# A change to a kernel

A Trainium2 kernel in Tile. Each change is traced through the code before it is run; then its result is given, and at the end why.

## The inputs

From the reference program:

~~~python
D_MODEL = 2048
BATCH = 1
SEQ = 512
DEPTH = 1
CHUNK = 64
MEM_TOKENS = 256
NORM_EPS = 1e-6
GDN_HEAD_DIM = 128
GDN_WIDTH = D_MODEL // 2
GDN_HEADS = GDN_WIDTH // GDN_HEAD_DIM
GDN_CONV = 4
GDN_COLS = 4 * GDN_WIDTH + 2 * GDN_HEADS
RWKV_HEAD_DIM = 64
RWKV_WIDTH = D_MODEL - GDN_WIDTH
RWKV_HEADS = RWKV_WIDTH // RWKV_HEAD_DIM
RWKV_DECAY_RANK = 64
RWKV_AAA_RANK = 64
RWKV_GATE_RANK = 160
RWKV_GN_EPS = 64e-5
RWKV_COLS = 3 * RWKV_WIDTH + RWKV_DECAY_RANK + RWKV_AAA_RANK + RWKV_GATE_RANK
IN_PROJ_COLS = GDN_COLS + RWKV_COLS
XA_HEADS = 4
XA_HEAD_DIM = D_MODEL // XA_HEADS
D_FF = 4 * D_MODEL
kernel_name = "hybrid_gdn_rwkv7_xattn_block"
~~~

The reference program's inputs, by name, type and shape:

~~~text
x: float32 [1, 512, 2048]
mem: float32 [1, 256, 2048]
norm_mix: float32 [1, 2048]
w_in: float32 [1, 2048, 7472]
gdn_conv_w: float32 [1, 4, 3072]
gdn_A_log: float32 [1, 8]
gdn_dt_bias: float32 [1, 8]
gdn_norm_w: float32 [1, 128]
rwkv_mu: float32 [1, 3360]
rwkv_w0: float32 [1, 1024]
rwkv_w2: float32 [1, 64, 1024]
rwkv_a0: float32 [1, 1024]
rwkv_a2: float32 [1, 64, 1024]
rwkv_g2: float32 [1, 160, 1024]
rwkv_k_k: float32 [1, 1024]
rwkv_k_a: float32 [1, 1024]
rwkv_r_k: float32 [1, 16, 64]
rwkv_ln_w: float32 [1, 1024]
rwkv_ln_b: float32 [1, 1024]
w_out: float32 [1, 2048, 2048]
norm_xattn: float32 [1, 2048]
norm_mem: float32 [1, 2048]
xattn_wq: float32 [1, 2048, 2048]
xattn_wk: float32 [1, 2048, 2048]
xattn_wv: float32 [1, 2048, 2048]
xattn_wo: float32 [1, 2048, 2048]
norm_mlp: float32 [1, 2048]
mlp_w_up: float32 [1, 2048, 8192]
mlp_w_down: float32 [1, 8192, 2048]
norm_final: float32 [2048]
~~~

## The kernel

This version passes the check below. Parts that the changes do not touch are left out, as marked.

~~~python
import math
from contextlib import ExitStack
import numpy as np
import concourse.bass as bass
import concourse.tile as tile
from concourse import mybir
F32 = mybir.dt.float32
F32R = mybir.dt.float32r
AF = mybir.ActivationFunctionType
ALU = mybir.AluOpType
AX = mybir.AxisListType
PSUM = bass.MemoryType.PSUM
DRAM = bass.MemoryType.DRAM
P = 128
T = 512
# ... lines 16 to 22 left out
for _n, _w in (("ident", 128), ("ones", 128), ("mA", 128),
               ("lv64", 2 * 64), ("cen", 64), ("sneg", 128), ("mbias", 128),
# ... lines 25 to 37 left out
def constants():
# ... lines 39 to 54 left out
    put("cen", np.tile(np.eye(64) - 1.0 / 64, (2, 1)))
# ... lines 56 to 59 left out
def build(tc, I, out):
    nc = tc.nc
    V, S, GP, PE = nc.vector, nc.scalar, nc.gpsimd, nc.tensor
# ... lines 63 to 66 left out
    pw = es.enter_context(tc.tile_pool(name="pw", bufs=1))
    pa = es.enter_context(tc.tile_pool(name="pa", bufs=1))
# ... lines 69 to 93 left out
    def psb(nm, tag="mx", bufs=2):
        return tile_of(ps, [P, 512], F32, tag, nm, bufs)
    def mm(o, l, r, start=True, stop=True):
        PE.matmul(o, l, r, start=start, stop=stop)
# ... lines 98 to 100 left out
    def split(src, hi, lo, gain=None):
        if gain is None:
            S.copy(hi, src)
# ... lines 104 to 110 left out
    def wraw():
        wcnt[0] += 1
        return tile_of(pw, [P, 1024], F32, "wraw", f"wraw{wcnt[0]}", NWR)
    def wsplit():
        scnt[0] += 1
        return (tile_of(pw, [P, 1024], F32R, "whi", f"whi_{scnt[0]}", NWS),
                tile_of(pw, [P, 1024], F32R, "wlo", f"wlo_{scnt[0]}", NWS))
# ... lines 118 to 123 left out
    def gemm(pt, wsrc, nk, hi, lo):
        for h in range(nk // 8):
            wh, wl = wload(wsrc[:, h * 1024:(h + 1) * 1024] if nk > 8 else wsrc)
            for kk in range(8):
                k = h * 8 + kk
                sl = slice(kk * P, (kk + 1) * P)
                mm(pt, wh[:, sl], hi[k], start=(k == 0), stop=False)
                mm(pt, wh[:, sl], lo[k], start=False, stop=False)
                mm(pt, wl[:, sl], hi[k], start=False, stop=(k == nk - 1))
    clock = dict.fromkeys(("PE", "DVE", "ACT", "POOL", "SP"), 0.0)
    landed, seen, slot, holder, turns = {}, {}, {}, {}, {}
    state = {"table": "", "dma": 0.0, "shape": None}
    CROSS = 150.0
    def tile_of(pool, shape, dt, tag, nm, bufs):
        t = pool.tile(shape, dt, tag=tag, name=nm, bufs=bufs)
        turns[tag] = turns.get(tag, -1) + 1
        slot[t.tensor.name] = (tag, turns[tag] % bufs)
        holder[tag, turns[tag] % bufs] = t.tensor.name
        return t
    def where(a):
        n = a.tensor.name
        k = slot.get(n, n)
        assert holder.get(k, n) == n, (n, holder[k])
        return k
    class Lane:
        def __init__(self, eng, key, wait=0.0, margin=0.0):
            self.eng, self.key, self.slack = eng, key, (wait, margin)
        def __getattr__(self, nm):
            def op(*a, **k):
                aps = [x for x in list(a) + [k[n] for n in sorted(k) if n != "out"] if isinstance(x, bass.AP)]
                out = k["out"] if "out" in k else aps.pop(0)
                return self.key, nm, getattr(self.eng, nm), a, k, out, aps, self.slack
            return op
    SL, SM = Lane(nc.sync, "SP", wait=6000.0), Lane(nc.sync, "SP", margin=2500.0)
    DV, AC, GS, TE, SY = (Lane(e, k) for e, k in ((V, "DVE"), (S, "ACT"), (GP, "POOL"), (PE, "PE"), (nc.sync, "SP")))
    def cost(op):
        eng, nm, _, a, k, out, ins, _ = op
        n = out.free_size()
        if eng == "PE":
            l = ins[0]
            if l.dtype == F32R:
                return n * 0.417 + (13.3 if state["shape"] is None else 120.0)
            sh = (l.partition_size(), l.free_size())
            sw = 0 if state["shape"] == sh or sh == (128, 128) else 100
# ... lines 168 to 174 stand in the diff
                return 60 + 0.3 * n
            if nm == "tensor_scalar":
                return 210 + 0.45 * n
            if nm == "tensor_tensor_scan":
                return 90 + 2.2 * n
            return 190 + 1.05 * n if nm == "scalar_tensor_tensor" else 154 + 1.05 * n
        if eng == "ACT":
            need = {AF.Tanh: "e", AF.Ln: "l", AF.Exp: "e"}.get(a[2] if len(a) > 2 else None)
            return (140 + 0.885 * n + 80 * sum(isinstance(x, bass.AP) for x in k.values())
                    + (40 if len(a) > 2 else 0) + (1283 if need and need != state["table"] else 0))
        if eng == "POOL":
            return 116 + 0.75 * n if nm == "memset" else 235 + 2.3 * n
        return 100.0
    def start(op):
        eng, out = op[0], where(op[5])
        t = clock[eng]
        for b, log in [(where(i), landed) for i in op[6]] + [(out, landed), (out, seen)]:
            x, by = log.get(b, (0.0, eng))
            if eng == "SP" and by == "DMA" and b == out and log is landed:
                continue
            t = max(t, x + op[7][0] + (0.0 if by == eng else CROSS))
        return t
    def issue(op):
        eng, nm, f, a, k, out, ins, slack = op
        t = start(op)
        d = cost(op)
        f(*a, **k)
        if eng == "SP":
            clock[eng] = t + (620 if any(x.tensor.name[:2] in ("bg", "nd") for x in [out] + ins) else 330)
            size = math.prod(out.shape) * 4
            state["dma"] = max(state["dma"], t + 330) + size / 300
            t, eng = max(state["dma"] + 700, t + 2900) + slack[1], "DMA"
        else:
            t += d
            clock[eng] = t
        if eng == "PE":
            state["shape"] = None if ins[0].dtype == F32R else (ins[0].partition_size(), ins[0].free_size())
        if eng == "ACT" and len(a) > 2 and a[2] in (AF.Tanh, AF.Ln, AF.Exp):
            state["table"] = "l" if a[2] == AF.Ln else "e"
        landed[where(out)] = (t, eng)
        for i in ins:
            b = where(i)
            if seen.get(b, (0.0, 0))[0] < t:
                seen[b] = (t, eng)
    events = set()
    chains = []
    def chain(gen, rank, done=None):
        chains.append([gen, rank, done, None, None])
    def after(*ev):
        return lambda: ev in events
    def run():
        while chains:
            best = None
            for c in list(chains):
                while c[3] is None:
                    if c[4] is not None:
                        if not c[4]():
                            break
                        c[4] = None
                    try:
                        r = next(c[0])
                    except StopIteration:
                        chains.remove(c)
                        if c[2] is not None:
                            events.add(c[2])
                        break
# ... lines 241 to 258 stand in the diff
        if bias is None:
            yield AC.activation(o, o, AF.Exp, scale=-0.5)
        else:
            yield AC.activation(o, o, AF.Exp, scale=-0.5, bias=bias)
    def split_(src, hi, lo, gain=None):
        if gain is None:
            yield AC.copy(hi, src)
            yield DV.tensor_tensor(out=lo, in0=src, in1=hi.bitcast(F32), op=ALU.subtract)
        else:
            yield AC.activation(hi, src, AF.Copy, scale=gain)
            yield DV.scalar_tensor_tensor(out=lo, in0=src, scalar=gain, in1=hi.bitcast(F32),
                                          op0=ALU.mult, op1=ALU.subtract)
    lock = []
    def sums_(pt, which, sq):
        yield lambda: not lock
        lock.append(pt)
        hi, lo = (tile_of(pm, [P, 512], F32R, t, f"{t}_{pt.tensor.name}", 1) for t in ("sumh", "suml"))
        yield from split_(sq, hi, lo)
        yield TE.matmul(pt, which, lo, start=True, stop=False)
        yield TE.matmul(pt, which, hi, start=False, stop=True)
        lock.pop()
    def act_tile(nm, dt=F32R):
        return tile_of(pa, [P, 512], dt, "act", nm, 32)
    mixd = [pd.tile([P, T], F32, name=f"mixd{i}", tag=f"mixd{i}") for i in range(16)]
    KQd = [pd.tile([P, 1024], F32, name=f"kqd{i}", tag=f"kqd{i}") for i in range(16)]
    VOd = [pd.tile([P, 8, 512], F32, name=f"vod{i}", tag=f"vod{i}") for i in range(4)]
    rstd = pc.tile([P, T], F32, name="rstd")
    pm_cm = tc.tile_pool(name="pm", bufs=1)
    pm = pm_cm.__enter__()
    cnt = [0]
    def tl(tag, w=512, bufs=1, shape=None):
        cnt[0] += 1
        return tile_of(pm, shape or [P, w], F32, tag, f"{tag}_{cnt[0]}", bufs)
    NSH = {"sr": 2, "st": 1, "sg": 2}
    def short(w=512, t="sr"):
        return tl(t, 512, NSH[t])[:, 0:w]
    manual = tc.manual_schedule()
    manual.__enter__()
    mem4 = [I["memT"][:, k4 * 4:k4 * 4 + 4, :] for k4 in range(4)]
    NSQ = (50, 51, 52, 53)
    wq = [("w", I["w_in"][n][:, h * 1024:(h + 1) * 1024]) for h in range(2) for n in range(2)]
    for n in range(2, NIN):
# ... lines 301 to 317 left out
    def loader():
        w = nm = 0
        for i, (kind, _) in enumerate(wq):
            yield lambda: i in raws
            if kind == "w":
                if w in (2, 3):
                    hi, lo = (tile_of(pm, [P, 1024], F32R, t, f"w{t}", 1) for t in ("BK", "AR", "GA", "GB")[2 * w - 4:2 * w - 2])
# ... lines 325 to 329 left out
                if w in piece:
                    yield after("piece", w)
# ... lines 332 to 344 left out
    def consts():
# ... lines 346 to 348 left out
        events.add(("consts",))
# ... lines 350 to 352 left out
    def pieces():
        for i in piece:
            halves[i] = hi, lo = wsplit()
            yield from split_(piece[i], hi[:, 0:512], lo[:, 0:512])
            events.add(("piece", i))
    def half(i):
        return lambda: i in halves and (i not in piece or ("piece", i) in events)
# ... lines 360 to 374 left out
    def xsum():
# ... lines 376 to 384 left out
        yield after("consts")
        pt = psb("pss", "scr", 1)
        yield TE.matmul(pt, ones, acc, start=True, stop=True)
# ... lines 388 to 393 left out
    def derived():
        yield DV.tensor_scalar(out=omu, in0=cols("mu"), scalar1=-1.0, scalar2=1.0, op0=ALU.mult, op1=ALU.add)
        for t in (hw0, ha0, hka, hgnw, hconv):
            yield DV.tensor_scalar(out=t, in0=t, scalar1=0.5, scalar2=None, op0=ALU.mult)
        yield after("consts")
        yield DV.tensor_copy(onesr, ones)
        yield DV.memset(bonesr.bitcast(F32), 0.0)
        for h in (slice(0, 64), slice(64, 128)):
            yield DV.tensor_copy(bonesr[h, h], ones[h, h])
    ybuf = [pm.tile([P, 515], F32, name=f"y{i}") for i in range(NY)]
    yfree = list(range(NY))
    ys = {}
    def evict(n, pt):
        yield after("rstd")
        yield lambda: bool(yfree)
        b = yfree.pop(0)
        yield DV.tensor_tensor(out=ybuf[b][:, 3:515], in0=pt, in1=rstd, op=ALU.mult)
        ys[n] = b
        events.add(("py", n))
    def gemm_(pts, his, los, first, nk=KD, left=None):
        w = len(pts)
        for h in range(nk // 8):
            for j in range(w):
                yield half(first + h * w + j)
            for kk in range(8):
                k = h * 8 + kk
                sl = slice(kk * P, (kk + 1) * P)
# ... lines 421 to 423 left out
                for j, pt in enumerate(pts):
                    wh, wl = halves[first + h * w + j]
                    yield TE.matmul(pt, wh[:, sl], his[k], start=(k == 0), stop=False)
                    yield TE.matmul(pt, wh[:, sl], los[k], start=False, stop=False)
                    yield TE.matmul(pt, wl[:, sl], his[k], start=False, stop=(k == nk - 1))
                if left:
                    events.add((left, k))
# ... lines 431 to 433 left out
    def projections():
# ... lines 435 to 438 left out
        for n in range(2, NIN):
            if n == NSQ[3] + 3:
                yield after("macc")
                pt = psb("pms", "mm", 2)
                mc = ybuf[macc[0]]
                yield TE.matmul(pt[:, 0:M], ones, mc[:, 0:M], start=True, stop=False)
                yield TE.matmul(pt[:, 0:M], ones, mc[:, M:2 * M], start=False, stop=True)
                chain(memnorm(pt, mc[:, M:2 * M]), 1)
            if n >= 4:
                yield after("py", n - 2)
# ... lines 449 to 451 left out
        yield after("py", NIN - 2)
        kpt = {}
        for i, (n, h) in enumerate(kpo):
            if h == 0:
                yield after("kp", n - 2) if n >= 2 else after("py", NIN - 1)
# ... lines 457 to 460 left out
            for k in range(8 * h, 8 * h + 8):
                yield lambda: len(mhl) > k
                sl = slice(k % 8 * P, k % 8 * P + P)
                ab = [TE.matmul(pt, wh[:, sl], mhl[k], start=k == 0, stop=k == KD - 1),
                      TE.matmul(pt[:, 0:M], wl[:, sl], mhl[k][:, 0:M], start=False, stop=False)]
# ... lines 466 to 472 left out
        for i in range(2 * KD):
            n, g = i // 2, i % 2
            yield after("kp", KD - 2 + i) if i < 2 else after("kq", i - 2)
# ... lines 476 to 478 left out
            for hh, pt in enumerate(pts):
                for d in range(4):
                    k = g * 8 + hh * 4 + d
                    sl = slice((hh * 4 + d) * P, (hh * 4 + d + 1) * P)
                    ab = [TE.matmul(pt, wh[:, sl], khl[k], start=d == 0, stop=d == 3),
                          TE.matmul(pt[:, 0:M], wl[:, sl], khl[k][:, 0:M], start=False, stop=False)]
# ... lines 485 to 487 left out
    def kevict(n, pt, hi, lo):
        if n == 0:
            yield after("mrs")
        else:
            yield after("kp", n - 1)
        u, t, mw = rstd[:, M:2 * M], ybuf[macc[0]][:, 0:M], ybuf[macc[0]][:, M:2 * M]
        yield AC.copy(u, pt[:, M:2 * M])
        yield DV.tensor_tensor(out=t, in0=pt[:, 0:M], in1=u, op=ALU.add)
        yield DV.tensor_tensor(out=t, in0=t, in1=mw, op=ALU.mult)
        yield from split_(t, hi, lo)
        events.add(("kp", n))
        if n == KD - 1:
            yield after("mrs", 1)
            yfree.append(macc[0])
    def qevict(i, pts):
        yield lambda: bool(yfree)
        b = yfree.pop(0)
        for hh, pt in enumerate(pts):
            o = ybuf[b][:, hh * M:(hh + 1) * M]
            yield AC.copy(o, pt[:, 0:M])
            yield DV.tensor_tensor(out=o, in0=o, in1=pt[:, M:2 * M], op=ALU.add)
        events.add(("kq", i))
        yield SY.dma_start(KQd[i // 2][:, i % 2 * 512:i % 2 * 512 + 512], ybuf[b][:, 0:512])
        yfree.append(b)
    def shiftmix(n, mi, o):
        yield after("py", n)
        y = ybuf[ys[n]]
        yield AC.activation(o, y[:, 2:514], AF.Copy, scale=col("mu", mi))
        yield DV.scalar_tensor_tensor(out=o, in0=y[:, 3:515], scalar=omu[:, mi:mi + 1],
                                      in1=o, op0=ALU.mult, op1=ALU.add)
        yfree.append(ys.pop(n))
    wa = pq.tile([P, T], F32, name="wa")
# ... lines 520 to 522 left out
    def rows():
# ... lines 524 to 526 left out
        g8 = slice(32, 40)
        b8 = slice(64, 72)
        yield after("rstd")
        yield AC.activation(nA, col("alog"), AF.Exp)
        yield DV.tensor_scalar(out=nA, in0=nA, scalar1=-1.0, scalar2=None, op0=ALU.mult)
# ... lines 532 to 534 left out
        yield after("derived")
        yield from shiftmix(0, 0, wa)
        yield AC.activation(wa[0:64, :], wa[0:64, :], AF.Tanh)
        sg1, y2 = tl("gAq"), tl("gkt")
        yield from shiftmix(1, 1, sg1)
        yield AC.activation(sg1, sg1, AF.Tanh, scale=0.5)
        yield DV.tensor_scalar(out=sg1, in0=sg1, scalar1=0.5, scalar2=0.5, op0=ALU.mult, op1=ALU.add)
        yield from split_(sg1, sgh, sgl)
        events.add(("lowrank",))
# ... lines 544 to 546 left out
        yield DV.tensor_scalar(out=y2[0:32, :], in0=y2[0:32, :], scalar1=0.5, scalar2=0.5,
                               op0=ALU.mult, op1=ALU.add)
        yield AC.copy(sst[0:32, :], y2[0:32, :])
        yield AC.copy(sst[64:96, :], y2[0:32, :])
        yield DV.tensor_tensor(out=y2[0:32, :], in0=y2[0:32, :], in1=sst[0:32, :].bitcast(F32), op=ALU.subtract)
        yield AC.copy(sst[32:64, :], y2[0:32, :])
        x_, e_ = short(t="st"), tl("gkn")
        yield DV.tensor_scalar(out=x_[g8, :], in0=y2[g8, :], scalar1=col("dtb")[g8, :], scalar2=None, op0=ALU.add)
        yield DV.scalar_tensor_tensor(out=e_[g8, :], in0=x_[g8, :], scalar=-1.0, in1=x_[g8, :],
                                      op0=ALU.mult, op1=ALU.min)
        yield AC.activation(e_[g8, :], e_[g8, :], AF.Exp)
        yield AC.activation(e_[g8, :], e_[g8, :], AF.Ln, bias=b_one[g8, :])
        yield DV.scalar_tensor_tensor(out=x_[g8, :], in0=x_[g8, :], scalar=0.0, in1=e_[g8, :],
                                      op0=ALU.max, op1=ALU.add)
        yield DV.tensor_scalar(out=x_[g8, :], in0=x_[g8, :], scalar1=nA[g8, :], scalar2=None, op0=ALU.mult)
        yield DV.tensor_tensor_scan(out=R[g8, :], data0=rs128[g8, :], data1=x_[g8, :], initial=0.0,
                                    op0=ALU.mult, op1=ALU.add)
# ... lines 564 to 566 left out
        yield DV.tensor_tensor(out=t3[g8], in0=R3[g8, :, P - 1:P].broadcast_to([8, 4, P]),
                               in1=R3[g8], op=ALU.subtract)
        yield AC.activation(R[96:104, :], tail[g8, :], AF.Exp)
        yield DV.tensor_scalar(out=R[b8, :], in0=R[b8, :], scalar1=0.5, scalar2=0.5, op0=ALU.mult, op1=ALU.add)
        pt = psb("prt", "scg", 1)
        for c in range(4):
            yield TE.transpose(pt[:, c * P:(c + 1) * P], R[:, c * P:(c + 1) * P], ident)
        yield SY.dma_start(Rd, R[32:96, :])
        yield DV.tensor_copy(RT, pt.rearrange("p (c a b) -> p c a b", a=4, b=32)[:, :, 1:4, 0:8])
    hA, hB = HALF = slice(0, 64), slice(64, 128)
    solving = []
    TAU = [0] * 4 + [1] * 4
    def pairs(*lists):
        for i in range(0, max(map(len, lists)), 2):
            for l in lists:
                yield from l[i:i + 2]
# ... lines 583 to 604 left out
    def inverse_blocks(nm, store, m, tags, temps, ready, out, moved=False):
# ... lines 606 to 628 left out
        for t, b in (("T", Td), ("U", Ud)):
            yield SY.dma_start(views(bg[m, t])[1], b)
        for t, dst in (("T", Tm), ("U", Tt)):
            full = views(bg[m, t])[0]
            n = m // 2
            for z in (0, 1):
                if t == "T" or not moved:
                    yield SM.dma_start(dst[HALF[z]], full[:, z * n:z * n + n, :])
                else:
                    for c in (0, n // 2):
                        yield SM.dma_start(dst[HALF[z ^ (c > 0)], c:c + n // 2, :],
                                           full[:, z * n + c:z * n + c + n // 2, :])
        out += [Tm, Tt]
    def inverse_levels(nm, Tm, Tt, N3, tags, big):
# ... lines 643 to 645 left out
        def prod(a, b, out, l, r):
            return TE.matmul(out[HALF[b]], l[HALF[a]], r[HALF[a]], start=True, stop=True)
        for l in range(2):
            mk = K("lv64")[:, l * 64:(l + 1) * 64].unsqueeze(1).broadcast_to([P, 2, 64])
            xt = tl(tags[0])
            X = v(xt)
            px = [psb(f"{nm}x{l}", "mg"), psb(f"{nm}w{l}", "mg")]
            pr = lambda c, r: prod(r, r ^ c // 2, col64(px[c // 2], c % 2), N3[:, c, r * 64:r * 64 + 64], Tm[:, c, :])
            yield from pairs([pr(*x) for x in L], [pr(*x) for x in H])
            for f in (0, 1):
                yield DV.tensor_tensor(out=X[:, f * 2:f * 2 + 2], in0=v(px[f])[:, 0:2], in1=mk, op=ALU.mult)
            A, B = psb(f"{nm}u{l}", "mg"), psb(f"{nm}t{l}", "mg")
            tx = lambda c, a, b, o, n: prod(a, b, col64(o, n), Tt[:, c, :], X[:, c, :])
            xt_ = lambda c, a, b, o, n: prod(a, b, col64(o, n), X[:, c, :], Tt[:, c, :])
            if l == 0:
                yield from pairs([tx(c, r, r, A, 4 + c) for c, r in L] + [xt_(c, r, r, A, c) for c, r in L + H],
                                 [tx(c, 1 - r, r, B, c - 2) for c, r in H])
                yield DV.tensor_tensor(out=Tm[:, 0:2], in0=Tm[:, 0:2], in1=v(A[:, 256:512])[:, 0:2], op=ALU.add)
                yield DV.tensor_tensor(out=Tm[:, 2:4], in0=Tm[:, 2:4], in1=v(B)[:, 0:2], op=ALU.add)
                yield DV.tensor_tensor(out=Tt, in0=Tt, in1=v(A), op=ALU.add)
                for a, b, x in ((hA, hB, 64), (hB, hA, 0)):
                    yield AC.copy(big[b, 2:4, x:x + 64], Tt[a, 2:4])
        yield from pairs([p for c in (0, 1) for p in (tx(c, 0, 0, A, c), xt_(c, 1, 1, A, c))],
                         [p for c in (2, 3) for p in (tx(c, 1, 0, B, c - 2), xt_(c, 0, 1, B, c - 2))])
        for f, pt in ((0, A), (2, B)):
            yield DV.tensor_tensor(out=Tm[hA, f:f + 2], in0=Tm[hA, f:f + 2], in1=v(pt)[hA, 0:2], op=ALU.add)
        for f, pt, x in ((0, A, Tt[hB, 0:2]), (2, B, big[hB, 2:4, 64:128])):
            yield DV.tensor_tensor(out=big[hB, f:f + 2, 64:128], in0=x, in1=v(pt)[hB, 0:2], op=ALU.add)
        ys_ = [prod(0, 1, col64(B, 4 + c), N3[:, c, 64:128], Tm[:, c, :]) for c in range(4)]
        us = [xt_(c, c // 2, 0, (A, B)[c // 2], 2 + c % 2) for c in (0, 2, 1, 3)]
        for p in zip(us, ys_):
            yield from p
        Y = xt[:, 256:512]
        yield DV.tensor_copy(Y[hB], B[hB, 256:512])
        for f, pt, x in ((0, A, Tt[hA, 0:2]), (2, B, big[hA, 2:4, 0:64])):
            yield DV.tensor_tensor(out=big[hA, f:f + 2, 0:64], in0=x, in1=v(pt)[hA, 2:4], op=ALU.add)
        for c in range(4):
            yield TE.matmul(col64(A, 4 + c)[hA], Y[hB, c * 64:(c + 1) * 64], big[hB, c, 64:128], start=True, stop=True)
        yield DV.tensor_copy(big[hA, :, 64:128], v(A[:, 256:512])[hA])
    def rwkv(j):
        base = 3 + 7 * j
        js = slice(j * P, (j + 1) * P)
        lw = tl("lw", P)
        yield SM.dma_start(lw, I["w2a2"][:, js])
        c3 = lambda a: a.rearrange("p (c t) -> p c t", t=64)
# ... lines 691 to 698 stand in the diff
        yield AC.activation(tA, pA, AF.Tanh, scale=0.5, bias=ha0[:, j:j + 1])
        yield DV.tensor_scalar(out=tw, in0=tw, scalar1=-0.5 * C, scalar2=-0.5 * C, op0=ALU.mult, op1=ALU.add)
        Lg = short()
        yield DV.tensor_tensor_scan(out=Lg, data0=K("rst64"), data1=tw, initial=0.0, op0=ALU.mult, op1=ALU.add)
        E1 = tl("E1", shape=[P, 8, 65])
        yield DV.memset(E1[:, :, 0:1], 1.0)
        yield AC.activation(E1[:, :, 1:65], c3(Lg), AF.Exp)
        E2 = tl("E2")
        yield AC.activation(E2, Lg, AF.Exp, scale=-1.0)
        k_ = tl("k")
        yield from shiftmix(base + 1, 4 + 3 * j, k_)
        sq = short()
        yield AC.activation(sq, k_, AF.Square, scale=col("kk", j))
        pn = psb(f"pn{j}")
        yield from sums_(pn, bonesr, sq)
        kp = tl("kp")
# ... lines 715 to 720 stand in the diff
        yield from shiftmix(base, 3 + 3 * j, r_)
        v_ = tl("v")
        yield from shiftmix(base + 2, 5 + 3 * j, v_)
        if j:
            yield after("po", j - 1)
        lam = tl("lam", 8, 2)
        yield DV.tensor_copy(lam.unsqueeze(2), E1[:, :, 64:65])
        BK = tl("BK", shape=[P, 8, 2, 64])
        kE = short()
        yield DV.scalar_tensor_tensor(out=kE, in0=kk, scalar=0.5, in1=E2, op0=ALU.mult, op1=ALU.mult)
        AR = tl("AR", shape=[P, 8, 2, 64])
        yield DV.scalar_tensor_tensor(out=AR[:, :, 0, :], in0=c3(kk), scalar=-1.0, in1=E1[:, :, 0:64],
                                      op0=ALU.mult, op1=ALU.mult)
        yield DV.tensor_tensor(out=AR[:, :, 1, :], in0=c3(r_), in1=E1[:, :, 1:65], op=ALU.mult)
        for h, a, b in ((hA, 0, 1), (hB, 1, 0)):
            yield DV.scalar_tensor_tensor(out=BK[h, :, a, :], in0=c3(tA)[h], scalar=1.0, in1=c3(kE)[h],
                                          op0=ALU.add, op1=ALU.mult)
            yield DV.tensor_tensor(out=BK[h, :, b, :], in0=c3(kp)[h], in1=c3(E2)[h], op=ALU.mult)
        flat = lambda a: a.rearrange("p a b -> p (a b)")
        G = [tl(f"G{nm}", shape=[P, 8, P]) for nm in "AB"]
        GA, GB = G
        for q in range(2):
            pgs = [psb(f"pg{nm}{j}_{q}") for nm in "AB"]
            for c in range(4):
                for pg, h in zip(pgs[::-1], (hB, hA)):
                    yield TE.matmul(pg[:, c * P:(c + 1) * P], flat(BK[h, q * 4 + c]), flat(AR[h, q * 4 + c]),
                                    start=True, stop=True)
            for pg, g in zip(pgs, G):
                yield DV.tensor_tensor(out=g[:, q * 4:q * 4 + 4, :], in0=pg.rearrange("p (c t) -> p c t", t=P),
                                       in1=K("mA").unsqueeze(1).broadcast_to([P, 4, P]), op=ALU.mult)
        def store(full):
            yield SY.dma_start(full[:, 0:8, :], GA[hA, :, 0:64])
            yield SY.dma_start(full[:, 8:16, :], GB[hB, :, 0:64])
        inv = []
        chain(inverse_blocks(f"ri{j}", store, 16, ("k", "r", "E2"), lambda: (short(), short(240)), lambda: True, inv,
                             True), 1, ("ri", j))
        yield DV.scalar_tensor_tensor(out=kp, in0=r_, scalar=col("rk", j), in1=kp, op0=ALU.mult, op1=ALU.mult)
        pb = psb(f"pb{j}")
        yield from sums_(pb, bonesr, kp)
        if j:
            yield after("end", j - 1)
        bon = tl("bon")
        yield DV.tensor_tensor(out=bon, in0=pb, in1=v_, op=ALU.mult)
        events.add(("bon", j))
        CS = [slice(c * 64, (c + 1) * 64) for c in range(8)]
        L4, H4 = [(h, c) for c in range(4) for h in (0, 1)], [(h, c) for c in range(4, 8) for h in (0, 1)]
        def prod(a, b, out, l, r):
            return TE.matmul(out[HALF[b]], l[HALF[a]], r[HALF[a]], start=True, stop=True)
        Kt = tl("Kt")
        pks = [psb(f"pk{nm}_{j}") for nm in "AB"]
        for c in range(8):
            for h, pk in zip((hB, hA), pks[::-1]):
                yield TE.transpose(pk[:, CS[c]], flat(BK[h, c]), ident[h, h])
        for h, x, y, pk in ((hA, 0, hB, pks[0]), (hB, 64, hA, pks[1])):
            yield AC.copy(BTz[h, :, x:x + 64], c3(pk)[h, 0:7])
            yield AC.copy(Kt[y], pk[y])
        if j:
            yield after("end", j - 1)
        pv = psb(f"pv{j}")
        pat = [psb(f"pat{j}"), psb(f"pau{j}", "scr", 1)]
        tr = lambda h, c: prod(h, h ^ TAU[c], pat[TAU[c]][:, CS[c % 4]], AR[:, c, 0, :], ident[:, HALF[h]])
        vs = [prod(h, 1 - h, pv[:, CS[c]], v_[:, CS[c]], K("cen")) for h, c in L4 + H4]
        yield from pairs([tr(*x) for x in L4], vs)
        yield from (tr(*x) for x in H4)
        UV = tl("BK", shape=[P, 2, 512])
        U, VV = UV[:, 0], UV[:, 1]
        yield AC.copy(VV, pv)
        At = tl("kp")
        for f in (0, 1):
            yield AC.copy(At[:, f * 256:f * 256 + 256], pat[f][:, 0:256])
        pak, pkv = [psb(f"pak{j}"), psb(f"pal{j}", "scr", 1)], psb(f"pkv{j}")
        kv = lambda h, c: prod(1 - h, 1 - h ^ (1 - TAU[c]), pak[1 - TAU[c]][:, CS[c % 4]], G[h][:, c, 0:64], VV[:, CS[c]])
        yield from pairs([kv(*x) for x in H4], [kv(*x) for x in L4] +
                         [prod(1 - h, h, pkv[:, CS[c]], Kt[:, CS[c]], VV[:, CS[c]]) for h, c in (L4 + H4)[:14]])
        AkV = tl("tA")
        for f in (0, 1):
            yield AC.copy(AkV[:, f * 256:f * 256 + 256], pak[1 - f][:, 0:256])
        Qs = tl("Qs")
        yield DV.tensor_tensor(out=c3(Qs)[:, 1:8], in0=c3(pkv)[:, 0:7],
                               in1=lam[:, 0:7].unsqueeze(2).broadcast_to([P, 7, 64]), op=ALU.mult)
        lg = tl("lg", 2 * P)
        yield SL.dma_start(lg[:, 0:P], I["g2a"][:, js])
        for r in range(3):
            yield SL.dma_start(lg[r * 32:r * 32 + 32, P:2 * P], I["g2b"][:, js])
        yield after("ri", j)
        Tt = inv[1]
        Tm = inv[0]
        for l in range(2):
            X = c3(tl("k"))
            mk = K("lv64")[:, l * 64:(l + 1) * 64].unsqueeze(1).broadcast_to([P, 4, 64])
            px = [psb(f"ri{j}x{l}"), psb(f"ri{j}w{l}")]
            pr = lambda h, c: prod(h, h ^ TAU[c], px[TAU[c]][:, CS[c % 4]], G[h][:, c, 0:64], Tm[:, c, :])
            yield from pairs([pr(*x) for x in L4], [pr(*x) for x in H4])
            for f in (0, 1):
                yield DV.tensor_tensor(out=X[:, f * 4:f * 4 + 4], in0=c3(px[f])[:, 0:4], in1=mk, op=ALU.mult)
            p2 = psb(f"ri{j}u{l}")
            up = [prod(h ^ TAU[c], h ^ TAU[c], p2[:, CS[c]], X[:, c, :], Tt[:, c, :]) for h, c in L4 + H4]
            if l == 0:
                p1 = [psb(f"ri{j}s{l}", "scr", 1), psb(f"ri{j}t{l}")]
                pr = lambda h, c: prod(h ^ TAU[c], h, p1[TAU[c]][:, CS[c % 4]], Tt[:, c, :], X[:, c, :])
                yield from pairs([pr(*x) for x in L4] + up, [pr(*x) for x in H4])
                for f in (0, 1):
                    c = slice(f * 4, f * 4 + 4)
                    yield DV.tensor_tensor(out=Tm[:, c], in0=Tm[:, c], in1=c3(p1[f])[:, 0:4], op=ALU.add)
            else:
                pov = psb(f"pov{j}")
# ... lines 827 to 833 stand in the diff
        l, r = ([p for x in z for p in pr(*x)] for z in (L4, H4))
        yield from pairs(l[0::2] + l[5::2], r[0::2] + r[1::2])
        for h in (0, 1):
            for f in (0, 1):
                c = slice(f * 4 or 1, f * 4 + 4)
                yield AC.copy(WTz[HALF[h], c.start - 1:c.stop - 1, h * 64:h * 64 + 64],
                              c3(pq_[f])[HALF[h], c.start - f * 4 + 4:8])
        for f in (0, 1):
            yield DV.tensor_copy(U[:, f * 256:f * 256 + 256], pq_[f][:, 0:256])
        if j < 7:
            chain(rwkv(j + 1), 3)
        lgs = tile_of(pm, [P, 3 * P], F32R, "lgs", f"lgs{j}", 1)
        yield AC.copy(lgs[0:96, 0:2 * P], lg[0:96, :])
        yield AC.copy(lgs[96:128, 0:P], lg[96:128, 0:P])
        yield DV.tensor_tensor(out=lgs[:, 2 * P:3 * P], in0=lg[:, 0:P], in1=lgs[:, 0:P].bitcast(F32), op=ALU.subtract)
        yield DV.tensor_tensor(out=lgs[64:96, P:2 * P], in0=lg[64:96, P:2 * P], in1=lgs[64:96, P:2 * P].bitcast(F32),
                               op=ALU.subtract)
        for c in range(7):
            if c > 0:
                p1 = psb(f"rs1_{j}_{c}", "scr", 1)
                yield TE.matmul(p1[:, 0:64], WTz[:, c - 1, :], Qs[:, CS[c]], start=True, stop=True)
                yield DV.tensor_tensor(out=U[:, CS[c]], in0=p1[:, 0:64], in1=U[:, CS[c]], op=ALU.add)
            p3 = psb(f"rs3_{j}_{c}", "scr", 1)
            lm, nx = lam[:, c:c + 1], CS[c + 1]
            if c > 0:
                yield DV.scalar_tensor_tensor(out=Qs[:, nx], in0=Qs[:, CS[c]], scalar=lm, in1=Qs[:, nx],
                                              op0=ALU.mult, op1=ALU.add)
            yield TE.matmul(p3[:, 0:64], BTz[:, c, :], U[:, CS[c]], start=True, stop=True)
            yield DV.scalar_tensor_tensor(out=Qs[:, nx], in0=p3[:, 0:64], scalar=lm, in1=Qs[:, nx],
                                          op0=ALU.mult, op1=ALU.add)
# ... lines 864 to 878 stand in the diff
        pvr = psb(f"pvr{j}", "scr", 1)
        yield from sums_(pvr, bonesr, sq)
        yield from rsq_(sq, pvr, 1.0 / 64, b_gn)
        pg = psb(f"pgt{j}", "scr", 1)
        gh, gl, gs = lgs[:, 0:P], lgs[:, 2 * P:3 * P], lgs[0:96, P:2 * P]
        for n, (l, r) in enumerate(((gh, sgh), (gh, sgl), (gl, sgh), (gs, sst[0:96]))):
            yield TE.matmul(pg, l, r, start=n == 0, stop=n == 3)
        yield DV.tensor_tensor(out=cen, in0=cen, in1=sq, op=ALU.mult)
        yield AC.activation(cen, cen, AF.Identity, scale=col("lnw", j), bias=col("lnb", j))
        yield DV.tensor_tensor(out=cen, in0=cen, in1=bon, op=ALU.add)
        yield DV.tensor_tensor(out=cen, in0=pg, in1=cen, op=ALU.mult)
        events.add(("end", j))
        yield SL.dma_start(mixd[8 + j], cen)
    def gdn(h):
        base = 3 + 7 * h + 3
        gsh = lambda w=512: short(w, "sg")
        c3 = lambda a: a.rearrange("p (c t) -> p c t", t=P)
        def conv(i, s, tag):
            yield after("py", base + i)
            y = ybuf[ys[base + i]]
            a = tl(tag)
            cv = lambda i: hconv[:, (s * 8 + h) * 4 + i:(s * 8 + h) * 4 + i + 1]
            yield AC.activation(a, y[:, 0:512], AF.Copy, scale=cv(0))
            for n in range(1, 4):
                yield DV.scalar_tensor_tensor(out=a, in0=y[:, n:n + 512], scalar=cv(n), in1=a,
                                              op0=ALU.mult, op1=ALU.add)
            yfree.append(ys.pop(base + i))
            t = gsh()
            yield AC.activation(t, a, AF.Tanh)
            yield DV.scalar_tensor_tensor(out=a, in0=t, scalar=1.0, in1=a, op0=ALU.add, op1=ALU.mult)
            return a
        def normed(x, bias, tag, nm):
            sq = gsh()
            yield AC.activation(sq, x, AF.Square)
            pn = psb(f"gn{h}_{nm}", "mg")
            yield from sums_(pn, onesr, sq)
            yield from rsq_(sq, pn, 1.0, b_eps6, bias)
            xn = tl(tag)
            yield DV.tensor_tensor(out=xn, in0=x, in1=sq, op=ALU.mult)
            return xn
        yield after("rows")
        yield after("zeros")
# ... lines 921 to 928 left out
        for c in range(4):
            cs = slice(c * P, (c + 1) * P)
            yield DV.scalar_tensor_tensor(out=E[:, cs], in0=E[:, cs], scalar=RT[:, c, 0, h:h + 1],
# ... lines 932 to 934 left out
        yield GS.tensor_tensor(out=c3(Es), in0=c3(E), in1=K("sneg").unsqueeze(1).broadcast_to([P, 4, P]), op=ALU.mult)
        kn = yield from normed(k_, None, "gkn", 0)
        kb = tl("gk")
        yield DV.tensor_tensor(out=kb, in0=kn, in1=B, op=ALU.mult)
        pkk = psb(f"pkk{h}", "mg")
        for c in range(4):
            cs = slice(c * P, (c + 1) * P)
            yield TE.matmul(pkk[:, cs], kn[:, cs], kb[:, cs], start=True, stop=True)
        NTm = Es
        yield DV.tensor_tensor(out=NTm, in0=pkk, in1=Es, op=ALU.mult)
        def store(full):
            yield SY.dma_start(full[:, 0:4, :], c3(NTm)[hA, :, 0:64])
            yield SY.dma_start(full[:, 4:8, :], c3(NTm)[hB, :, 64:128])
        inv = []
        chain(inverse_blocks(f"gi{h}", store, 8, ("gkn", "gk", "gqn"), lambda: (tl("sgi"), tl("sgj", 240)),
                             after("gq", h), inv, moved=True), 1, ("gi", h))
# ... lines 951 to 953 left out
        yield DV.tensor_tensor(out=wd, in0=kb, in1=EG, op=ALU.mult)
        yield DV.tensor_tensor(out=qd, in0=qn, in1=EG, op=ALU.mult)
        pqk = psb(f"pqk{h}", "mg")
        for c in range(4):
            cs = slice(c * P, (c + 1) * P)
            yield TE.matmul(pqk[:, cs], kn[:, cs], qn[:, cs], start=True, stop=True)
        Aq = tl("gAq")
        yield DV.tensor_tensor(out=Aq, in0=pqk, in1=E, op=ALU.mult)
        pkt = psb(f"pkt{h}", "mg")
        for c in range(4):
            cs = slice(c * P, (c + 1) * P)
            yield TE.transpose(pkt[:, cs], kn[:, cs], ident)
        kt = tl("gkt")
        yield DV.tensor_tensor(out=c3(kt), in0=c3(pkt), in1=RT[:, :, 2, h:h + 1].broadcast_to([P, 4, P]), op=ALU.mult)
        events.add(("gq", h))
        v_ = yield from conv(2, 2, "gv")
        pvt = psb(f"pvt{h}", "mg")
        for c in range(4):
            cs = slice(c * P, (c + 1) * P)
            yield TE.transpose(pvt[:, cs], v_[:, cs], ident)
        vb = tl("gv")
        yield DV.tensor_tensor(out=c3(vb), in0=c3(pvt), in1=RT[:, :, 1, h:h + 1].broadcast_to([P, 4, P]), op=ALU.mult)
        yield after("py", base + 3)
        z = ybuf[ys[base + 3]][:, 3:515]
        zt = gsh()
        yield AC.activation(zt, z, AF.Tanh, scale=0.5)
        zs = tl("gz")
        yield DV.scalar_tensor_tensor(out=zs, in0=zt, scalar=1.0, in1=z, op0=ALU.add, op1=ALU.mult)
        yfree.append(ys.pop(base + 3))
        yield after("gi", h)
        Tm, Tt = inv
        N3 = c3(NTm)
        yield from inverse_levels(f"gi{h}", Tm, Tt, N3, ("gkn", "gk", "gqn"), TtG)
        vns, Ss = tl("gE"), tl("gEG")
        for c in range(4):
            cs = slice(c * P, (c + 1) * P)
            r1 = vb[:, cs]
            if c > 0:
                p1 = psb(f"gs1_{h}_{c}", "scg", 1)
                yield TE.matmul(p1[:, 0:P], wd[:, cs], Ss[:, cs], start=True, stop=True)
                r1 = short(P, "sg")
                yield DV.tensor_tensor(out=r1, in0=vb[:, cs], in1=p1[:, 0:P], op=ALU.subtract)
            p2 = psb(f"gs2_{h}_{c}", "scg", 1)
            yield TE.matmul(p2[:, 0:P], TtG[:, c, :], r1, start=True, stop=True)
            yield DV.tensor_copy(vns[:, cs], p2[:, 0:P])
# ... lines 999 to 1001 left out
            yield TE.matmul(p3[:, 0:P], kt[:, cs], vns[:, cs], start=True, stop=True)
            nx = slice((c + 1) * P, (c + 2) * P)
            if c == 0:
                yield DV.tensor_copy(Ss[:, nx], p3[:, 0:P])
            else:
                yield DV.scalar_tensor_tensor(out=Ss[:, nx], in0=Ss[:, cs], scalar=eg[:, c:c + 1], in1=p3[:, 0:P],
                                              op0=ALU.mult, op1=ALU.add)
        po = psb(f"gpo{h}", "scg", 1)
        for c in range(4):
            cs = slice(c * P, (c + 1) * P)
            yield TE.matmul(po[:, cs], vns[:, cs], Aq[:, cs], start=True, stop=c == 0)
            if c > 0:
                yield TE.matmul(po[:, cs], Ss[:, cs], qd[:, cs], start=False, stop=True)
        o = tl("gkt")
        yield AC.copy(o, po)
# ... lines 1017 to 1021 left out
        yield DV.tensor_tensor(out=o, in0=o, in1=sq, op=ALU.mult)
        yield DV.scalar_tensor_tensor(out=o, in0=o, scalar=hgnw, in1=zs, op0=ALU.mult, op1=ALU.mult)
# ... lines 1024 to 1029 left out
    def squares(k4, raw):
# ... lines 1031 to 1041 left out
        if k4 == 3:
            events.add(("macc",))
    def memory(k4, raw):
        for i in range(4):
            k = 4 * k4 + i
            yield after("x", k // 2)
# ... lines 1048 to 1050 left out
    def memnorm(pt, mw):
        yield from rsq_(mw, pt[:, 0:M], 1.0 / 2048, b_eps6)
        events.add(("mrs",))
        yield lambda: all(("py", i) in events for i in range(NIN))
        yield AC.copy(mrs, mw)
        events.add(("mrs", 1))
    issue(pieceload(0))
    issue(xload(0))
    issue(pieceload(1))
    issue(xload(1))
    issue(rawload(0))
    issue(rawload(1))
    for k in range(2, 6):
        issue(xload(k))
    issue(rawload(2))
    for k in range(6, XA):
        issue(xload(k))
# ... lines 1068 to 1091 left out
    HA, HB = slice(0, M), slice(M, 2 * M)
    comb = [[None] * 8 for _ in range(7)]
    B11, T1, T2, T3, T4, B22, B21 = range(7)
    def put(i, k, src):
        t = comb[i][k]
        S.copy(t[:, HA], src)
# ... lines 1098 to 1114 left out
    def strassen(nm, pool, src, ks, done, used=None, first=False, wide=(), sums=None):
        w = len(ks) * P
        def raw(p_, tag, bufs, i):
            cnt[0] += 1
            r = p_.tile([P, 1024], F32, tag=tag, name=f"{tag}_{cnt[0]}", bufs=bufs)[:, 0:w] \
                if p_ is pw else p_.tile([P, pool[1]], F32, tag=tag, name=f"{tag}_{cnt[0]}", bufs=bufs)[:, 0:w]
# ... lines 1121 to 1123 left out
        def product(i, tag, a):
            cnt[0] += 1
            hi = pw.tile([P, 1024], F32R, tag="whi", name=f"whi{cnt[0]}", bufs=NWS)[:, 0:w]
            lo = pw.tile([P, 1024], F32R, tag="wlo", name=f"wlo{cnt[0]}", bufs=NWS)[:, 0:w]
# ... lines 1128 to 1131 left out
            for zs in (range(last), range(last, last + 1)) if first else (range(last + 1),):
                for z in zs:
                    k, sl = ks[z], slice(z * P, z * P + P)
# ... lines 1135 to 1148 left out
        def add(o, a, b, op=ALU.add):
            V.tensor_tensor(out=o, in0=a, in1=b, op=op)
# ... lines 1151 to 1154 left out
        a11 = raw(pw, "wraw", NWR, 0)
        if first:
            a12, a22 = raw(pw, "wraw", NWR, 3), raw(pw, "wraw", NWR, 2)
            a21 = wraw2(1)
        else:
            a21 = raw(pw, "wraw", NWR, 1)
# ... lines 1161 to 1164 left out
        S.copy(u1, p1[0])
# ... lines 1166 to 1221 left out
    def vmultiply(s):
        kind, n, h = vsteps[s]
        wh, wl = wts.pop(s)
        if kind == "v":
# ... lines 1226 to 1228 left out
            for k in range(h * 8, h * 8 + 8):
                sl = slice(k % 8 * P, k % 8 * P + P)
# ... lines 1231 to 1238 left out
        for mt in range(2):
            for e in range(2):
                d = h * 2 + e
                sl = slice(e * 512, e * 512 + 512)
# ... lines 1243 to 1247 left out
    def leave(s):
# ... lines 1249 to 1251 left out
        if kind == "v":
# ... lines 1253 to 1257 left out
            S.copy(u, pt[:, M:2 * M])
# ... lines 1259 to 1262 left out
        for mt, pt in enumerate(banks.pop(n)):
            ev = sl2()
            S.copy(ev, pt)
# ... lines 1266 to 1276 left out
    for s in range(64):
# ... lines 1278 to 1291 left out
        for t, x in srcs:
            S.copy(t[:, HA], x)
# ... lines 1294 to 1311 left out
    for p in range(8):
# ... lines 1313 to 1337 left out
        strassen(f"op{p}", (pz, 1024), [I["w_out"][p, i] for i in range(4)], list(range(8)), gained, used,
# ... lines 1339 to 1357 left out
    def attend(pt, wh, wl, half):
        for kk in range(4 * half, 4 * half + 4):
            sl = slice(kk * P, (kk + 1) * P)
# ... lines 1361 to 1363 left out
    for g in range(2):
        banks = (("mm", 2), ("mg", 2), ("mg", 2), ("mm", 2)), (("scr", 1), ("scg", 1), ("mm", 2), ("mm", 2))
        pts = [psb(f"sc{g}_{t}", *banks[g][t]) for t in range(4)]
        for n2 in range(8):
            cnt[0] += 1
            raw = pw.tile([P, 1024], F32, tag="wraw", name=f"kqr{cnt[0]}", bufs=NWR)
            for i in range(2):
                nc.sync.dma_start(raw[:, i * 512:(i + 1) * 512], KQd[2 * n2 + i][:, g * 512:(g + 1) * 512])
            wh = pw.tile([P, 1024], F32R, tag="whi", name=f"kqh{cnt[0]}", bufs=NWS)
            wl = pw.tile([P, 1024], F32R, tag="wlo", name=f"kql{cnt[0]}", bufs=NWS)
# ... lines 1374 to 1405 left out
        for e in range(2):
            for mt in range(2):
                pt = psb(f"ptr{g}_{e}_{mt}")
                for t in range(4):
                    PE.transpose(pt[:, t * P:(t + 1) * P], probs[t * 2 + e][:, mt * P:(mt + 1) * P], ident)
                kk = (g * 2 + e) * 2 + mt
                S.copy(phi[kk], pt)
# ... lines 1413 to 1444 left out
    pu_cm = tc.tile_pool(name="pu", bufs=1, reuse_waits="tile")
    pu = pu_cm.__enter__()
    uhl = [], []
    def usplit(f):
# ... lines 1449 to 1452 left out
        else:
            r = pu.tile([P, T], F32, tag="ur", name=f"ur{f}", bufs=1)
# ... lines 1455 to 1465 left out
    for p in range(32):
# ... lines 1467 to 1483 left out
        strassen(f"up{p}", (pu, 1024), [I["w_up"][p, i] for i in range(4)], list(range(8)), square, used, p == 0,
# ... lines 1485 to 1498 left out
    def multiply(s):
# ... lines 1500 to 1503 left out
        for k in range(8):
            sl = slice(k * P, k * P + P)
# ... lines 1506 to 1562 left out
def layout(inputs):
# ... lines 1564 to 1581 left out
    for j in range(8):
        s = slice(j * P, (j + 1) * P)
# ... lines 1584 to 1587 left out
    def put(name, arr, rows=slice(0, P)):
# ... lines 1589 to 1610 left out
    put("dtb", a["gdn_dt_bias"][0].reshape(8, 1), slice(32, 40))
    put("alog", a["gdn_A_log"][0].reshape(8, 1), slice(32, 40))
# ... lines 1613 to 1647 left out
~~~

## The check

Each version is built for the chip and then run in the instruction-level simulator with its race detector on. The run must end, and the outputs must be finite and agree with the reference within bounds. A version can fail by a data race, a semaphore race, a deadlock, NaN or inf, wrong values, a read of memory that it has not written, or a refusal by the build. The simulator fills memory that was never written with NaN and refuses most reads of bytes that still belong to an earlier tile. Tile gives a tile its slot at its first write; tiles of one tag take their slots in the order in which the code first writes them, while other ready work may be reordered; a deadlock over slots is found when the kernel is built.

## Change 1, to the kernel above

~~~diff
--- before.py
+++ after.py
@@ -168,7 +168,9 @@
             if nm == "transpose":
                 return sw + (110 if sh[0] > 64 else 40)
             if sh == (64, 64):
-                return sw + (32 if op[5].tensor.name[:2] in ("ri", "gi", "pa", "pv", "pu", "pw", "pk") else 59)
+                return sw + (32 if op[5].tensor.name[:2] in ("ri", "gi", "pa", "pv", "pu", "pw", "pk", "po", "pp") else 59)
+            if sh[0] < 128 and n == 512:
+                return sw + 530
             return sw + (115 if sh[0] < 128 and n == 128 else 2 * max(n * 0.84, 114))
         if eng == "DVE":
             if nm == "memset":
@@ -241,18 +243,19 @@
                     if callable(r):
                         c[4] = r
                     else:
-                        c[3] = r
+                        c[3] = r if isinstance(r, list) else [r]
                 if c[3] is None:
                     continue
-                t = start(c[3])
-                key = (t + (0 if c[3][0] == "PE" else 150 * c[1]), c[1])
+                t = max(start(o) for o in c[3])
+                key = (t + (0 if c[3][0][0] == "PE" else 150 * c[1]), c[1])
                 if best is None or key < best[0]:
                     best = (key, c)
             if best is None:
                 assert not chains or any(c[4] is None or c[4]() for c in chains), "stuck"
                 continue
             c = best[1]
-            issue(c[3])
+            for o in c[3]:
+                issue(o)
             c[3] = None
     def rsq_(o, x, scale, eps, bias=None):
         yield AC.activation(o, x, AF.Ln, bias=eps, scale=scale)
@@ -691,8 +694,8 @@
         yield after("lowrank")
         yield after("zeros")
         pW, pA = psb(f"pW{j}"), psb(f"pA{j}")
-        yield TE.matmul(pW, lw[0:64, :], wa[0:64, :], start=True, stop=True)
-        yield TE.matmul(pA, lw[64:128, :], wa[64:128, :], start=True, stop=True)
+        yield [TE.matmul(pW, lw[0:64, :], wa[0:64, :], start=True, stop=True),
+               TE.matmul(pA, lw[64:128, :], wa[64:128, :], start=True, stop=True)]
         tw = short()
         yield AC.activation(tw, pW, AF.Tanh, scale=0.5, bias=hw0[:, j:j + 1])
         tA = tl("tA")
@@ -715,6 +718,7 @@
         yield DV.tensor_scalar(out=kp, in0=tA, scalar1=-1.0, scalar2=hka[:, j:j + 1], op0=ALU.add, op1=ALU.mult)
         yield DV.scalar_tensor_tensor(out=kp, in0=kp, scalar=1.0, in1=k_, op0=ALU.add, op1=ALU.mult)
         yield from rsq_(sq, pn, 1.0, b_eps6)
+        events.add(("front", j))
         kk = short()
         yield DV.scalar_tensor_tensor(out=kk, in0=k_, scalar=col("kk", j), in1=sq, op0=ALU.mult, op1=ALU.mult)
         r_ = tl("r")
@@ -827,7 +831,9 @@
                 yield from pairs(up, [prod(1 - h, h, pov[:, CS[c]], VV[:, CS[c]], G[h][:, c, 64:128]) for h, c in L4 + H4])
             yield DV.tensor_tensor(out=Tt, in0=Tt, in1=c3(p2), op=ALU.add)
         ov = tl("Kt")
-        yield AC.copy(ov, pov)
+        SWAP = ((slice(0, P), slice(0, P), slice(0, 256)), (hA, hB, slice(256, 512)), (hB, hA, slice(256, 512)))
+        for o, i, c in SWAP:
+            yield AC.copy(ov[i if c.start else o, c], pov[o, c])
         pq_ = [psb(f"pu{j}"), psb(f"pwt{j}")]
         pr = lambda h, c: (prod(h ^ TAU[c], h, pq_[TAU[c]][:, CS[c % 4]], Tt[:, c, :], AkV[:, CS[c]]),
                            prod(h ^ TAU[c], h, pq_[TAU[c]][:, CS[c % 4 + 4]], At[:, CS[c]], Tt[:, c, :]))
@@ -864,15 +870,19 @@
         p1 = psb(f"rs1_{j}_7", "scr", 1)
         yield TE.matmul(p1[:, 0:64], WTz[:, 6, :], Qs[:, CS[7]], start=True, stop=True)
         yield DV.tensor_tensor(out=U[:, CS[7]], in0=p1[:, 0:64], in1=U[:, CS[7]], op=ALU.add)
-        po = psb(f"po{j}", "scr", 1)
-        for c in range(7, 0, -1):
-            for a in HALF:
-                yield TE.matmul(po[a, CS[c]], Qs[a, CS[c]], AR[a, c, 1, :], start=c == 7, stop=False)
-        for c in range(8):
-            for a, g in zip(HALF, G):
-                yield TE.matmul(po[a, CS[c]], U[a, CS[c]], g[a, c, 64:128], start=False, stop=c == 7)
+        if j < 7:
+            yield after("front", j + 1)
+        pos = [psb(f"po{j}", "scr", 1), psb(f"pp{j}")]
+        oq = lambda h, c: TE.matmul(pos[TAU[c]][HALF[h ^ TAU[c]], CS[c % 4]], Qs[HALF[h], CS[c]], AR[HALF[h], c, 1, :],
+                                    start=c in (3, 7), stop=False)
+        ou = lambda h, c: TE.matmul(pos[TAU[c]][HALF[h ^ TAU[c]], CS[c % 4]], U[HALF[h], CS[c]],
+                                    G[h][HALF[h], c, 64:128], start=False, stop=c in (3, 7))
+        of = lambda f, *cs: [f(h, c) for c in cs for h in (0, 1)]
+        yield from pairs(of(oq, 7, 6, 5, 4), of(oq, 3, 2, 1) + of(ou, 0))
+        yield from pairs(of(ou, 4, 5, 6, 7), of(ou, 1, 2, 3))
         cen = short(t="st")
-        yield DV.tensor_tensor(out=cen, in0=po, in1=ov, op=ALU.add)
+        for o, i, c in SWAP:
+            yield DV.tensor_tensor(out=cen[o, c], in0=pos[c.start > 0][i, 0:256], in1=ov[i, c], op=ALU.add)
         events.add(("po", j))
         sq = tl("Qs")
         yield AC.activation(sq, cen, AF.Square)
~~~

### Trace

1. The hunks, in diff order.
   - `cost`: the prefixes "po" and "pp" join the cheap 64x64 list, and a new 512-column price is added. Estimated times change.
   - `run`: a yielded operation becomes a list, `start` is taken as a maximum, and every member is issued.
   - `rwkv`: the `pW` and `pA` matmuls are yielded as one list.
   - `rwkv`: a new event `("front", j)` follows the first `rsq_`.
   - `ov` (tag "Kt"): one copy of `pov` becomes three, with halves exchanged for columns 256:512.
   - Output stage: a wait on `("front", j + 1)` is added, and bank `po` (tag "scr", 1 slot) is joined by `pp` (tag "mx", 2 slots). Matmul placement and order change, and `cen` is formed by three adds.

2. `run`. Does every reader of `c[3]` accept a list? An operation is the tuple returned by `Lane.op`, so `[r]` wraps it. `c[3][0][0]` is then the engine key of the first member, and `issue` gets single operations. Direct calls such as `issue(pieceload(0))` bypass the list. `c[3] = None` comes after the whole list is issued, so a generator resumes only once all of its members are emitted. The two matmuls write different tiles, `pW` and `pA`, and read `lw` and `wa`. This closes.

3. Copies into `ov`. For `c = slice(0, 256)`, `c.start` is 0, so the destination is `ov[o, c]` on all partitions. The second entry writes `ov[hB, 256:512]` from `pov[hA, 256:512]`, and the third writes `ov[hA, 256:512]` from `pov[hB, 256:512]`. Together they cover 128 x 512 of `ov`. Each operand of the second and third copies is a 64-partition range taken through dim 0. The kernel's own `AC.copy(big[b, 2:4, x:x + 64], Tt[a, 2:4])` already moves across halves on this engine. `pov` sits in "mx", and `pq_ = [psb(...), psb(...)]` is evaluated after the third copy has been issued, so its slot is retaken only after its last read. Values and slot both agree.

4. Accumulation in the two banks. `TAU` is 0 for c = 0..3 and 1 for 4..7. For c below 4, head h writes half h of `pos[0]` at `CS[c]`; otherwise it writes half 1 - h of `pos[1]` at `CS[c - 4]`.
   - First trips of `pairs`: (h0,c7), (h1,c7), (h0,c3), (h1,c3). All four have `start=True`, so both halves of both banks are opened by their first matmul. The Trainium skill's page on PSUM says that `first_mm` clears the written bits over the whole bank in the quadrants written, and that a later write without it overwrites where the bit is clear.
   - Middle trips: c6, c2, c5, c1 with `start=False` land on columns with clear bits, so they overwrite.
   - End of the first call: c4 overwrites, then `ou` c0 overwrites `CS[0]` of `pos[0]`. Column block 0 has no `oq` term, just as `range(7, 0, -1)` had none.
   - Second call: lists of 8 and 6. `ou` 4, 5, 6, 7 adds in `pos[1]` and 1, 2, 3 adds in `pos[0]`; c7 and c3 come last and carry `stop=True`.

   No second `start` falls on an open group. The operands stay `Qs[HALF[h]]`, `AR[HALF[h]]`, `U[HALF[h]]` and `G[h][HALF[h]]`, as the removed loops had them.

5. Do two row tiles meet in one bank and quadrant? In `pos[0]`, rows 0-63 write partitions 0-63 and rows 64-127 write 64-127. In `pos[1]`, rows 0-63 write 64-127 and rows 64-127 write 0-63. Each bank x quadrant therefore has exactly one row tile. The measured collision on the PSUM page is for different row tiles in one bank x quadrant, and pairs of different engines on different quadrants of one bank ran clean. The bank is also shared by different column tiles. This closes.

6. Is `cen` matched with `ov`? The first add takes `pos[False]`, i.e. `pos[0][:, 0:256]`, plus `ov[:, 0:256]`. The second writes `cen[hA, 256:512]` from `pos[1][hB, 0:256]` and `ov[hB, 256:512]`: head 0 of c4..7 sits in hB of `pos[1]`, and step 3 put `pov[hA]` into `ov[hB]`. The third is the mirror. Both inputs start at the same partition, only one is PSUM, and just the output shifts by 64. The Trainium skill's VectorE page judges input and output start quadrants separately, and its hang needs two SBUF inputs in different quadrants; two PSUM inputs are forbidden. Legal, and every byte of `cen` is written before `AF.Square` reads it.

7. Slots for `pp` in "mx". Could `pp` evict a live tile of `rwkv(j + 1)`? Before "front" that generator allocates `pW`, `pA` and `pn`. Their reads are the two Tanh activations and the Ln in `rsq_`, all issued before `events.add(("front", j))`. Between there and `yield after("po", j - 1)`, which for the successor means `("po", j)`, it allocates only SBUF tiles: `kk`, `r_`, `v_`. Its `pgs` come later. `("po", j)` is added after all three `cen` adds are issued, so `pp` cannot be retaken before its reads. Without the front wait, `pp` could have taken a slot in the middle of that stretch; the wait closes it. At j = 7 no successor exists. Whether the lines left out for the later projections use "mx" at that time is not shown.

8. Can the new wait hang? `chain(rwkv(j + 1), 3)` is called before the wait, for j < 7 exactly. To reach "front" the successor needs `lowrank`, `zeros`, `("py", 3 + 7(j+1) + 1)` and the `sums_` lock. None of the printed lines on that path wait on `("po", j)` or `("end", j)`. Chain j holds no lock while waiting. The `ybuf` entries it used were freed in its own `shiftmix` calls, and those of the gdn head are freed in `gdn`, whose printed waits name no rwkv event. For j = 6 the need is py 53, below the macc wait at n = 56. `ybuf` count and the gdn start lines are left out, so nothing is inferred there.

9. Does the successor's front overwrite anything still needed by the later output stage? `AR`, `BK` (holding U), `GA`, `GB` and `Qs` are retaken only after `("po", j)`. "tA", "kp", "k", "r" and "E2" had their last reads in `pq_` and earlier, before the successor was chained. `cen` uses "st", which the front does not touch. `where` also asserts the holder at each issue.

10. Weighing. The exchange of halves is consistent from `pov` through `pos` to `cen`, the accumulation flags open each bank and half once, and `pp` is bracketed by "front" and "po". The riskiest new access is `pp` in the shared "mx" slots, closed by `yield after("front", j + 1)` and by the successor's wait on `("po", j)`. What remains is possible contention in lines left out. The forecast is a pass.

Verdict before the run: it passes the check (chance of passing: 88 in 100).

### Result

The version passed the check. It also gave the right result on a Trainium2 chip.

## Why change 1 passed

A near version failed with a data race:

~~~text
PsumBankConflict: PSUM bank conflict (core 0): PE WRITE(po0_1767) and the earlier PE WRITE(po0_1767) both use PSUM bank 4, partitions 0-31, and nothing orders them: the earlier instruction is PE instruction #844 and engine PE is only synchronized with PE instructions through #835. PSUM collision: two Tensor Engine matmuls from different row tiles (stationary operands at SBUF partitions 64 and 0, tiling mode 64x64) write the same PSUM bank quadrant (partitions 0-63 and 0-63) without ordering. The PE array runs different row tiles of one tiling mode concurrently; on trn2 this is NRT error 1004 (PSUM_COLLISION) at 4 or more fp32 columns per matmul and silently wrong sums at 1-2 columns.
[cut]
~~~

From that version to this one (the hunks that bear on the fault; 5 others are left out):

~~~diff
--- before.py
+++ after.py
@@ -867,9 +871,11 @@
         yield TE.matmul(p1[:, 0:64], WTz[:, 6, :], Qs[:, CS[7]], start=True, stop=True)
         yield DV.tensor_tensor(out=U[:, CS[7]], in0=p1[:, 0:64], in1=U[:, CS[7]], op=ALU.add)
-        po = psb(f"po{j}", "scr", 1)
-        oq = lambda h, c: TE.matmul(po[HALF[h ^ TAU[c]], CS[c]], Qs[HALF[h], CS[c]], AR[HALF[h], c, 1, :],
-                                    start=c == 7, stop=False)
-        ou = lambda h, c: TE.matmul(po[HALF[h ^ TAU[c]], CS[c]], U[HALF[h], CS[c]], G[h][HALF[h], c, 64:128],
-                                    start=False, stop=c == 7)
+        if j < 7:
+            yield after("front", j + 1)
+        pos = [psb(f"po{j}", "scr", 1), psb(f"pp{j}")]
+        oq = lambda h, c: TE.matmul(pos[TAU[c]][HALF[h ^ TAU[c]], CS[c % 4]], Qs[HALF[h], CS[c]], AR[HALF[h], c, 1, :],
+                                    start=c in (3, 7), stop=False)
+        ou = lambda h, c: TE.matmul(pos[TAU[c]][HALF[h ^ TAU[c]], CS[c % 4]], U[HALF[h], CS[c]],
+                                    G[h][HALF[h], c, 64:128], start=False, stop=c in (3, 7))
         of = lambda f, *cs: [f(h, c) for c in cs for h in (0, 1)]
         yield from pairs(of(oq, 7, 6, 5, 4), of(oq, 3, 2, 1) + of(ou, 0))
@@ -877,5 +883,5 @@
         cen = short(t="st")
         for o, i, c in SWAP:
-            yield DV.tensor_tensor(out=cen[o, c], in0=po[i, c], in1=ov[i, c], op=ALU.add)
+            yield DV.tensor_tensor(out=cen[o, c], in0=pos[c.start > 0][i, 0:256], in1=ov[i, c], op=ALU.add)
         events.add(("po", j))
         sq = tl("Qs")
~~~

The easiest place to break is the output stage, where the two 64-row tiles of the PE array now cross between output halves. `TE.matmul(pos[TAU[c]][HALF[h ^ TAU[c]], CS[c % 4]], Qs[HALF[h], CS[c]], ...)` gives each row tile its own half of each bank. With `TAU[c]` 0, rows 0-63 write partitions 0-63 of `pos[0]`; with 1 they write partitions 64-127 of `pos[1]`, and rows 64-127 take the other halves. No bank and quadrant receives both row tiles.

The near version used the same `HALF[h ^ TAU[c]]` but one tile, `po`. Its first `pairs` trip puts (h0, c7) and (h1, c7) beside (h0, c3) and (h1, c3). Head 1 at c7 and head 0 at c3 both write partitions 0-63 of that bank from row tiles 64 and 0. The message names such a pair, two writes to `po0_1767` from stationary partitions 64 and 0; which c they belong to is likely c7 and c3. `pos = [psb(f"po{j}", "scr", 1), psb(f"pp{j}")]` prevents it.

The deciding rule is in the message and on the PSUM page: different row tiles of one tiling mode must not write one bank quadrant unordered. The replaced kernel kept row tile and output half equal through `po[a, CS[c]]`, so it was safe with one bank.

The trace in hindsight. The forecast was right. Step 5 decided it: it lists the four bank halves and finds one row tile in each, which is exactly what the near version lacked. Step 4's recount of the accumulation starts holds: c7 and c3 open the halves, and nothing reopens them. The result settles that the "front" wait does not hang and that `pp` in the "mx" slots loses no live tile, which steps 7 and 8 left partly to lines not printed. The limit of one PSUM tensor input per VectorE instruction, which step 6 uses, stands on the PSUM page. The conclusion of that step holds.

To carry over. When small matmuls are crossed between halves of a PSUM tile so that row tiles can overlap, list for each bank and quadrant which row tile writes it. Two different ones of one tiling mode need separate quadrants, separate banks or an ordering.
